# A change to a kernel

A Trainium2 kernel in Tile. Each change is traced through the code before it is run; then its result is given, and at the end why.

## The inputs

From the reference program:

~~~python
D_MODEL = 1024
BATCH = 1
SEQ = 512
DEPTH = 2
GRID_W = 64
CTX_LEN = 256
HEAD_DIM = 64
ATTN_WIDTH = D_MODEL // 2
ATTN_HEADS = ATTN_WIDTH // HEAD_DIM
KV_HEADS = ATTN_HEADS // 4
GQA_GROUP = ATTN_HEADS // KV_HEADS
Q_BLOCK = 128
ATTN_SCALE = HEAD_DIM ** -0.5
ROPE_THETA = 10000.0
ROPE_NF = HEAD_DIM // 4
DN_WIDTH = D_MODEL - ATTN_WIDTH
DN_DIM = 64
DN_HEADS = DN_WIDTH // DN_DIM
DN_SCALE = DN_DIM ** -0.5
CONV_K = 5
CHUNK = 64
N_GROUPS = 4
EXPERTS_PER_GROUP = 8
N_EXPERTS = N_GROUPS * EXPERTS_PER_GROUP
TOP_K = 2
EXPERT_FF = D_MODEL // 4
MOE_BLOCK = 128
EPS = 1e-6
PROJ_SIZES = (ATTN_WIDTH, KV_HEADS * HEAD_DIM, KV_HEADS * HEAD_DIM, 3 * DN_WIDTH, DN_WIDTH, 2 * DN_HEADS, 2 * DN_HEADS)
PROJ_DIM = sum(PROJ_SIZES)
SPLIT_IDX = tuple(int(v) for v in np.cumsum(PROJ_SIZES)[:-1])
kernel_name = "hybrid_gqa_gdn_hmoe_diffusion_trunk"
_drawn_inputs = setup_inputs
def setup_inputs(seed: int = 0) -> dict:
    key = jax.random.key(seed)
    ks = jax.random.split(key, 24)
    f32 = jnp.float32
    nrm = lambda k, shape, s: jax.random.normal(k, shape, f32) * s
    gain = lambda k, shape: 1.0 + 0.05 * jax.random.normal(k, shape, f32)
    dt = jnp.exp(jax.random.uniform(ks[10], (DEPTH, 2, DN_HEADS), f32, math.log(1e-3), math.log(1e-1)))
    return {
        "x": nrm(ks[0], (BATCH, SEQ, D_MODEL), 1.0),
        "c": nrm(ks[1], (BATCH, D_MODEL), 1.0),
        "ctx": nrm(ks[2], (BATCH, CTX_LEN, D_MODEL), 1.0),
        "c_ctx": nrm(ks[3], (D_MODEL,), 1.0),
        "ada_w": nrm(ks[4], (DEPTH, D_MODEL, 6 * D_MODEL), 0.5 * D_MODEL ** -0.5),
        "ada_b": nrm(ks[5], (DEPTH, 6 * D_MODEL), 0.01),
        "norm_mix_w": gain(ks[6], (DEPTH, D_MODEL)),
        "norm_ffn_w": gain(ks[7], (DEPTH, D_MODEL)),
        "w_in": nrm(ks[8], (DEPTH, D_MODEL, PROJ_DIM), D_MODEL ** -0.5),
        "q_norm_w": gain(ks[9], (DEPTH, HEAD_DIM)),
        "k_norm_w": gain(ks[11], (DEPTH, HEAD_DIM)),
        "conv_w": nrm(ks[12], (DEPTH, CONV_K, 3 * DN_WIDTH), CONV_K ** -0.5),
        "dn_A_log": jnp.log(jax.random.uniform(ks[13], (DEPTH, 2, DN_HEADS), f32, 1.0, 16.0)),
        "dn_dt_bias": dt + jnp.log(-jnp.expm1(-dt)),
        "dn_norm_w": gain(ks[14], (DEPTH, DN_DIM)),
        "w_out": nrm(ks[15], (DEPTH, D_MODEL, D_MODEL), D_MODEL ** -0.5),
        "rg_w": nrm(ks[16], (DEPTH, D_MODEL, N_GROUPS), D_MODEL ** -0.5),
        "rg_b": nrm(ks[17], (DEPTH, N_GROUPS), 0.01),
        "re_w": nrm(ks[18], (DEPTH, D_MODEL, N_EXPERTS), D_MODEL ** -0.5),
        "re_b": nrm(ks[19], (DEPTH, N_EXPERTS), 0.01),
        "w1": nrm(ks[20], (DEPTH, N_EXPERTS, D_MODEL, EXPERT_FF), D_MODEL ** -0.5),
        "w3": nrm(ks[21], (DEPTH, N_EXPERTS, D_MODEL, EXPERT_FF), D_MODEL ** -0.5),
        "w2": nrm(ks[22], (DEPTH, N_EXPERTS, EXPERT_FF, D_MODEL), EXPERT_FF ** -0.5),
        "final_norm_w": gain(ks[23], (D_MODEL,)),
    }
def setup_inputs(seed=0):
    import zlib
    import numpy as np
    out = dict(_drawn_inputs(seed))
    spreads = {}
    factors = {'ada_b': 3.284,
     'q_norm_w': 8.0,
     'k_norm_w': 8.0,
     'dn_norm_w': 3.62,
     'rg_b': 24.218,
     're_b': 5.218}
    for name, (base, spread) in spreads.items():
        noise = np.random.default_rng([zlib.crc32(name.encode()), seed]).standard_normal(out[name].shape)
        drawn = base * np.exp(spread * noise) if base else spread * noise
        out[name] = __import__('jax').numpy.asarray(drawn.astype(out[name].dtype))
    for name, factor in factors.items():
        out[name] = (out[name] * factor).astype(out[name].dtype)
    return out
~~~

## The kernel

This version passes the check below. Parts that the changes do not touch are left out, as marked.

~~~python
import math
from contextlib import ExitStack
import numpy as np
import concourse.bass as bass
import concourse.tile as tile
import concourse.bacc as bacc
from concourse import mybir
from concourse.bass_utils import run_bass_kernel_spmd
from concourse._compat import with_exitstack
F32 = mybir.dt.float32
F32R = mybir.dt.float32r
I32 = mybir.dt.int32
AF = mybir.ActivationFunctionType
OP = mybir.AluOpType
# ... lines 15 to 17 left out
P = 128
D = 1024
NT = 6
NCTX = 2
DEPTH = 2
NH = 8
HD = 64
# ... lines 25 to 33 left out
def const_table():
# ... lines 35 to 37 left out
    def put(name, a):
# ... lines 39 to 43 left out
        parts.append(a)
        off += a.shape[1]
    p = np.arange(P)
    put("ident", np.eye(P))
# ... lines 48 to 58 left out
    same = (p[:, None] // 64) == (p[None, :] // 64)
    put("same", same)
    put("cum0", same & (p[:, None] <= p[None, :]))
    put("cum1", same & (p[:, None] >= p[None, :]))
    hs = np.zeros((P, 2))
    hs[:64, 0] = 1.0
    hs[64:, 1] = 1.0
    put("half", hs)
    ind = np.zeros((P, 2, 64))
    ind[:64, 0] = 1.0
    ind[64:, 1] = 1.0
    put("ind", ind)
    put("id2", np.tile(np.eye(64), (2, 1)))
    put("quad", np.stack([(p // 32) % 2 == 0, (p // 32) % 2 == 1], 1).astype(np.float32))
    put("before", p[:, None] < p[None, :])
    put("ones", np.ones((P, P)))
    put("iota", np.broadcast_to(np.arange(P), (P, P)))
    put("tok", p[:, None] + 128 * np.arange(NT)[None, :])
    rows = 512 // 64
    n = np.arange(512)
    pos = np.stack([n // 64, n % 64], -1).astype(np.float32)
    inv = (np.float32(10000.0) ** (-np.arange(16, dtype=np.float32) / np.float32(16)))
    ang = pos[..., None] * inv.astype(np.float32)
    put("cos", np.cos(ang).reshape(4, P, 32).transpose(1, 0, 2))
    put("sin", np.sin(ang).reshape(4, P, 32).transpose(1, 0, 2))
    return np.ascontiguousarray(np.concatenate(parts, 1)), cols
# ... lines 85 to 92 stand in the diff
PAIRS = (((0, 0), (0, 1), (1, 0), (1, 1)), ((2, 0), (2, 1), (5, 0), (5, 1)), ((3, 0), (3, 1), (4, 0), (4, 1)))
TILE_ORDER = (0, 1, 3, 4, 2, 5)
def gc(t):
    return t * P + (4 if t >= NCTX else 0)
class Model:
    def __init__(self, ctx, tc, t):
        self.tc, self.nc, self.t = tc, tc.nc, t
        self.cp = ctx.enter_context(tc.tile_pool(name="const", bufs=1, side=L))
        self.ps = ctx.enter_context(tc.tile_pool(name="ps", bufs=1, space=PSUM))
        self.dr = ctx.enter_context(tc.tile_pool(name="dr", bufs=1, space=DRAM))
        cst = self.cp.tile([P, CST.shape[1]], F32, name="cst")
        self.nc.sync.dma_start(cst, t["cst"])
        self.C = {k: cst[:, o:o + n] for k, (o, n) in CCOL.items()}
        self.ident = self.C["ident"]
    def pool(self, name, side=R):
        return self.tc.tile_pool(name=name, bufs=1, side=side, reuse_waits="tile")
    def psA(self, name):
        return self.ps.tile([P, 512], F32, tag="a", bufs=3, name=name)
    def psC(self, name):
        return self.ps.tile([P, 512], F32, tag="c", bufs=3, name=name)
    def psS(self, name):
        return self.ps.tile([P, 1024], F32, tag="s", bufs=1, name=name)
    def rsq(self, pool, a, name):
        nc = self.nc
        n = a.shape[1]
# ... lines 118 to 120 left out
        for _ in range(3):
# ... lines 122 to 125 left out
    def bcast(self, pool, src, name, bufs=1):
# ... lines 127 to 130 left out
    def wload(self, pool, src, bufs, name, w=0):
        k, m = src.shape[1], src.shape[2]
        raw = pool.tile([P, w or k * m], F32, tag="raw", bufs=bufs, name=name)
        self.nc.sync.dma_start(raw[:, :k * m].rearrange("p (k m) -> p k m", k=k), src)
        return raw[:, :k * m].rearrange("p (k m) -> p k m", k=k)
    def mm3(self, ps, ah, al, bh, bl, nk, first=True, last=True):
        n = 0
        for k in range(nk):
            for a, b in ((ah, bh), (ah, bl), (al, bh)):
                self.nc.tensor.matmul(ps, a(k), b(k), start=(first and n == 0), stop=(last and n == 3 * nk - 1))
                n += 1
    def cond(self):
        nc, t = self.nc, self.t
        cc = self.cp.tile([P, 8, 2], F32, name="cc")
        nc.sync.dma_start(cc[:, :, 0], t["c"][0].rearrange("(p k) -> p k", k=8))
        nc.sync.dma_start(cc[:, :, 1], t["c_ctx"].rearrange("(p k) -> p k", k=8))
        th = self.cp.tile([P, 8, 2], F32, name="cth")
        nc.scalar.activation(th, cc, AF.Tanh, scale=0.5)
        nc.vector.tensor_scalar(cc, cc, 0.5, None, op0=OP.mult)
        sc = self.cp.tile([P, 8, 32], F32, name="scp")
        nc.vector.memset(sc, 0.0)
        nc.vector.scalar_tensor_tensor(sc[:, :, 0:2], th, 1.0, cc, op0=OP.add, op1=OP.mult)
        self.sc = sc
        self.md = [self.dr.tile([2, 6 * D], F32, name="md%d" % i) for i in range(DEPTH)]
    def ada_unit(self, i, c0, pool, bufs):
        nc, t = self.nc, self.t
# ... lines 157 to 170 stand in the diff
        nc.sync.dma_start(self.md[i][:, c0:c0 + UNIT], mo)
    def ada(self, i, ch, pool, bufs=3):
        for u in range(4):
            self.ada_unit(i, ch * D + u * UNIT, pool, bufs)
    def norm_mix(self, i, xsrc, pool, hpool):
        nc, t = self.nc, self.t
        nT = pool.tile([P, 8, NT * P], F32, name="nT", tag="nT", bufs=1)
        for (t0, t1) in ((0, 2), (2, 6)):
            xs = []
            for tt in range(t0, t1):
                x = pool.tile([P, D], F32, tag="xn", bufs=4, name="xn")
                nc.sync.dma_start(x, xsrc(tt))
                sq = pool.tile([P, D], F32, tag="sq", bufs=1, name="sq")
                ss = pool.tile([P, 1], F32, tag="ss", bufs=2, name="ss")
                nc.scalar.activation(sq, x, AF.Square, accum_out=ss)
                nc.vector.tensor_scalar(ss, ss, 1.0 / D, EPS, op0=OP.mult, op1=OP.add)
                r = self.rsq(pool, ss, "rx")
                nc.vector.tensor_scalar(x, x, r, None, op0=OP.mult)
                xs.append(x)
            n = (t1 - t0) * P
            for k in range(8):
                ps = self.psC("nps")
                for j, x in enumerate(xs):
                    nc.tensor.transpose(ps[:, j * P:(j + 1) * P], x.rearrange("p (q k) -> p k q", k=8)[:, k, :], self.ident)
                nc.scalar.activation(nT[:, k, t0 * P:t1 * P], ps[:, :n], AF.Copy)
# ... lines 196 to 204 left out
        hh = hpool.tile([P, 8, NT * P], F32R, name="hh")
        hl = hpool.tile([P, 8, NT * P], F32R, name="hl")
        for k in range(8):
            for v, (a, b) in ((1, (0, 256)), (0, (256, 768))):
                nc.vector.tensor_scalar(nT[:, k, a:b], nT[:, k, a:b], sw[:, v, k:k + 1], m[:, v, 0, k:k + 1], op0=OP.mult, op1=OP.add)
            nc.scalar.activation(hh[:, k, :], nT[:, k, :], AF.Copy)
            eng = nc.gpsimd if k % 3 == 2 else nc.vector
            eng.tensor_tensor(hl[:, k, :], nT[:, k, :], hh[:, k, :], op=OP.subtract)
        return hh, hl
    def mix_params(self, i, pool):
# ... lines 215 to 233 left out
        ab = pool.tile([P, 2, 16], F32, name="ab16", tag="ab16")
# ... lines 235 to 243 left out
        ps = self.psC("cw")
        nc.tensor.transpose(ps[:, :60], cr, self.ident[:60, :60])
        cw = pool.tile([P, 5, 12], F32, name="cw", tag="cw")
        nc.scalar.activation(cw, ps[:, :60], AF.Copy, scale=0.5)
        return dict(wqk=wqk, rc=rc, rs=rs, ab=ab, dw=dw, cw=cw)
    def wunit(self, i, c0, n, pool):
        nc = self.nc
        raw = self.wload(pool, self.t["w_in"][i].rearrange("(p k) n -> p k n", k=8)[:, :, c0:c0 + n], 1, "wraw", WU)
        hi = pool.tile([P, WU], F32R, tag="whi", bufs=2, name="wh")[:, :8 * n].rearrange("p (k n) -> p k n", k=8)
        lo = pool.tile([P, WU], F32R, tag="wlo", bufs=2, name="wl")[:, :8 * n].rearrange("p (k n) -> p k n", k=8)
        for h in range(2):
            ks = slice(4 * h, 4 * h + 4)
            nc.scalar.activation(hi[:, ks], raw[:, ks], AF.Copy)
            nc.gpsimd.tensor_tensor(lo[:, ks], raw[:, ks], hi[:, ks], op=OP.subtract)
        return hi, lo
    def proj_nat(self, hh, hl, wh, wl, n, tiles, evac):
        for tt in tiles:
            ps = self.psA("pn")
# ... lines 262 to 264 left out
    def proj_conv(self, i, hh, hl, wh, wl, cw, f, fl, dst, pool, bufs):
# ... lines 266 to 274 left out
        for a, b, o in segs:
            ps = self.psA("pt")
            self.mm3(ps[:, :b - a], lambda k: wh[:, k, wc], lambda k: wl[:, k, wc], lambda k: hh[:, k, a:b], lambda k: hl[:, k, a:b], 8)
            nc.scalar.activation(xin[:, o:o + b - a], ps[:, :b - a], AF.Copy)
# ... lines 279 to 284 left out
    def qk_unit(self, mp, j, g, nh, qt, pool):
        nc = self.nc
        T = NT - qt
        x = g[:, qt:, :nh * HD].rearrange("p t (h d) -> p t h d", d=HD)
        sq = pool.tile([P, NT, UNIT], F32, tag="qsq", bufs=1, name="qsq")
        s4 = sq[:, qt:, :nh * HD].rearrange("p t (h d) -> p t h d", d=HD)
        nc.scalar.activation(s4, x, AF.Square)
        ss = pool.tile([P, T, nh], F32, tag="qss%d" % (T * nh), bufs=1, name="qss")
        nc.vector.tensor_reduce(ss, s4, axis=AX.X, op=OP.add)
        sf = ss.rearrange("p t h -> p (t h)")
        nc.vector.tensor_scalar(sf, sf, 1.0 / HD, EPS, op0=OP.mult, op1=OP.add)
        r = self.rsq(pool, sf, "qr").rearrange("p (t h) -> p t h", t=T)
        nc.vector.tensor_tensor(x, x, r[:, :, :, None].to_broadcast([P, T, nh, HD]), op=OP.mult)
        for tt in range(qt, NCTX):
            xs = g[:, tt, :nh * HD].rearrange("p (h d) -> p h d", d=HD)
            nc.gpsimd.tensor_tensor(xs, xs, mp["wqk"][:, j, None, :].to_broadcast([P, nh, HD]), op=OP.mult)
        for tt in range(NCTX, NT):
            xs = g[:, tt, :nh * HD].rearrange("p (h d) -> p h d", d=HD)
            y = sq[:, tt, :nh * HD].rearrange("p (h d) -> p h d", d=HD)
            tab = lambda k: mp[k][:, j, tt - NCTX]
            for b in range(2):
                src = xs.rearrange("p h (a b f) -> p h a b f", a=2, b=2)[:, :, :, 1 - b, :]
                dst = y.rearrange("p h (a b f) -> p h a b f", a=2, b=2)[:, :, :, b, :]
                nc.vector.tensor_tensor(dst, src, tab("rs")[:, :, b, :][:, None, :, :].to_broadcast([P, nh, 2, 16]), op=OP.mult)
            nc.gpsimd.tensor_tensor(xs, xs, tab("rc").rearrange("p a b f -> p (a b f)")[:, None, :].to_broadcast([P, nh, HD]), op=OP.mult)
            nc.gpsimd.tensor_tensor(xs, xs, y, op=OP.add)
    def kv_stacks(self, qd, pool):
        nc = self.nc
# ... lines 313 to 324 stand in the diff
            n = b - a
            ps = self.psA("kt")
            for tt in range(t0, t1):
                nc.tensor.transpose(ps[:, (tt - t0) * P:(tt - t0 + 1) * P], x[:, tt, :], self.ident)
            for e in range(2):
                o, q = 64 * e, 64 * (1 - e)
                nc.scalar.activation(ka[o:o + 64, e, a:b], ps[o:o + 64, :n], AF.Copy)
                nc.scalar.activation(ka[q:q + 64, e, a:b], ps[o:o + 64, :n], AF.Copy)
                nc.vector.tensor_tensor(kb[o:o + 64, e, a:b], ps[o:o + 64, :n], ka[o:o + 64, e, a:b], op=OP.subtract)
                nc.vector.tensor_copy(kb[q:q + 64, e, a:b], kb[o:o + 64, e, a:b])
        return ka, kb, vs
    def attn_head(self, h, qs, st, nq, nk, full, pool):
        nc = self.nc
# ... lines 338 to 344 stand in the diff
            for a in range(0, K, 512):
                b = min(K, a + 512)
                nc.tensor.matmul(ps[:, a:b], qt, ka[:, g, a:b], start=True, stop=False)
# ... lines 348 to 375 stand in the diff
        nc.vector.tensor_tensor(full[o:o + 64, :n], pv[o:o + 64, :n], tmp[o:o + 64, :n], op=OP.add)
    def attn_pair(self, st, qd, atd, pr, q0, nq, nk, pool):
        nc = self.nc
        n = nq * P
        x = pool.tile([P, 4, P], F32, tag="ql", bufs=2, name="ql")
        nc.sync.dma_start(x[:, :nq], qd[:, q0:q0 + nq, pr * P:(pr + 1) * P])
        ps = self.psA("qt")
        for q in range(nq):
            nc.tensor.transpose(ps[:, q * P:(q + 1) * P], x[:, q, :], self.ident)
        qs = pool.tile([P, 2, 512], F32R, tag="qs", bufs=2, name="qs")
        for e in range(2):
            o, r = 64 * e, 64 * (1 - e)
            nc.scalar.activation(qs[o:o + 64, e, :n], ps[o:o + 64, :n], AF.Copy)
            nc.vector.tensor_tensor(qs[r:r + 64, e, :n], ps[o:o + 64, :n], qs[o:o + 64, e, :n], op=OP.subtract)
        full = pool.tile([P, 512], F32, tag="fu", bufs=1, name="fu")
        for e in range(2):
            yield from self.attn_head(2 * pr + e, qs[:, e], st, nq, nk, full, pool)
        nc.sync.dma_start(atd[:, pr, q0 * P:(q0 + nq) * P], full[:, :n])
    def delta_scalars(self, mp, ba, ss, sp, pool):
        nc = self.nc
        sh = [P, 2, NT, NH]
        nat = ba.rearrange("p t (b d h) -> p b d t h", b=2, d=2)
        beta = sp.tile(sh, F32, name="beta", tag="beta")
        gr = sp.tile(sh, F32, name="gr", tag="gr")
        tmp = pool.tile(sh, F32, name="dtmp", tag="dtmp")
        tmp2 = pool.tile(sh, F32, name="dtmp2", tag="dtmp2")
        for d in range(2):
            nc.scalar.activation(beta[:, d], nat[:, 0, d], AF.Tanh, scale=0.5)
            dtb = mp["ab"][:, 1, d * NH:(d + 1) * NH]
            nc.vector.tensor_tensor(gr[:, d], nat[:, 1, d], dtb[:, None, :].to_broadcast([P, NT, NH]), op=OP.add)
# ... lines 406 to 410 left out
        for d in range(2):
            na = mp["ab"][:, 0, d * NH:(d + 1) * NH]
            nc.vector.tensor_tensor(gr[:, d], gr[:, d], na[:, None, :].to_broadcast([P, NT, NH]), op=OP.mult)
        a = pool.tile([P, 2 * NT * NH], F32, name="ssa96", tag="ssa96")
        nc.vector.tensor_scalar(a, ss[:, :96], EPS, None, op0=OP.add)
        r = self.rsq(pool, a, "r96").rearrange("p (a t h) -> p a t h", a=2, t=NT)
        a = a.rearrange("p (a t h) -> p a t h", a=2, t=NT)
        fq = sp.tile([P, NT, NH], F32, name="fq", tag="fq")
        nc.vector.tensor_scalar(fq, r[:, 0], HD ** -0.5, None, op0=OP.mult)
        nk = sp.tile([P, NT, NH], F32, name="nk", tag="nk")
        nc.vector.tensor_tensor(nk, a[:, 1], r[:, 1], op=OP.mult)
        r2 = pool.tile([P, NT, NH], F32, name="r2", tag="r2")
# ... lines 423 to 425 left out
        pg = self.psC("pg")
        for d in range(2):
            nc.tensor.matmul(pg[:, d * 48:(d + 1) * 48], self.C["cum%d" % d], gr[:, d].rearrange("p t h -> p (t h)"), start=True, stop=True)
        nc.tensor.matmul(pg[:, 96:192], self.C["same"], gr.rearrange("p d t h -> p (d t h)"), start=True, stop=True)
        gcum = sp.tile(sh, F32, name="gcum", tag="gcum")
        flat = lambda x: x.rearrange("p d t h -> p (d t h)")
        nc.scalar.activation(flat(gcum), pg[:, :96], AF.Copy)
        nc.vector.tensor_tensor(flat(tmp), pg[:, 96:192], flat(gcum), op=OP.subtract)
        sc = sp.tile([P, 3, 2, NT, NH], F32, name="sct", tag="sct")
# ... lines 435 to 438 left out
        pe = self.psC("pe")
# ... lines 440 to 443 left out
        el = sp.tile([P, 2, 2, NT, 4], F32, name="el", tag="el")
        nc.scalar.activation(el.rearrange("p c d t r -> p (c d t r)"), pe[:, :96], AF.Exp)
        return dict(bp=beta, gr=gr, gcum=gcum, fq=fq, nk=nk, sc=sc, el=el)
    def delta_kk(self, tt, dT, need, pool):
        nc = self.nc
        res = []
        for src in ((1, 0) if need else (1,)):
            sb = pool.tile([P, 512], F32, tag="kk", bufs=2, name="kks")
            pp = [self.psC("kk%d" % e) for e in range(2)]
            for h in range(NH):
                e = h % 2
                r = 64 * e
                for c2 in range(2):
                    cc = gc(tt) + 64 * c2
                    nc.tensor.matmul(pp[e][64 * c2:64 * c2 + 64, (h // 2) * 64:(h // 2 + 1) * 64], dT[1][r:r + 64, h // 2, cc:cc + 64], dT[src][r:r + 64, h // 2, cc:cc + 64],
                                     start=True, stop=True, tile_position=(r, 64 * c2))
            for e in range(2):
                nc.scalar.activation(sb.rearrange("p (r e i) -> p e r i", e=2, i=64)[:, e], pp[e][:, :256].rearrange("p (r i) -> p r i", i=64), AF.Copy)
            res.append(sb)
        return res
    def delta_intra(self, tt, d, kk, sc, uo, ad, db, pool):
        nc = self.nc
        gx = pool.tile([P, NH, HD], F32, tag="gx", bufs=1, name="gx")
        nc.gpsimd.tensor_tensor(gx, sc["gr"][:, d, tt, :, None].to_broadcast([P, NH, HD]), self.C["run%d" % d][:, None, :].to_broadcast([P, NH, HD]), op=OP.mult)
        pg = self.psC("gb")
        nc.tensor.matmul(pg, self.C["same"], gx.rearrange("p h i -> p (h i)"), start=True, stop=True)
        dd = pool.tile([P, 512], F32, tag="dd", bufs=2, name="dd")
        d3 = dd.rearrange("p (h i) -> p h i", i=HD)
        nc.vector.tensor_tensor(d3, pg.rearrange("p (h i) -> p h i", i=HD), sc["gcum"][:, d, tt, :, None].to_broadcast([P, NH, HD]), op=OP.subtract)
        nc.vector.tensor_tensor(d3, d3, self.C["mask%d" % d][:, None, :].to_broadcast([P, NH, HD]), op=OP.min)
        nc.scalar.activation(dd, dd, AF.Exp)
        nc.gpsimd.tensor_tensor(d3, d3, sc["bp"][:, d, tt, :, None].to_broadcast([P, NH, HD]), op=OP.mult)
# ... lines 476 to 483 left out
        nc.scalar.activation(uo, u3[:, :, 32 * qb:32 * qb + 32], AF.Copy)
        ud = pool.tile([P, NH, 32], F32, tag="ud", bufs=2, name="ud")
        nc.scalar.activation(ud, u3[:, :, 0:32], AF.Copy, scale=self.C["quad"][:, 0:1])
        nc.vector.scalar_tensor_tensor(ud, u3[:, :, 32:64], self.C["quad"][:, 1:2], ud, op0=OP.mult, op1=OP.add)
        src = ud
        if d == 1:
            src = pool.tile([P, NH, 32], F32, tag="utr", bufs=1, name="utr")
            nc.vector.transpose(src, ud)
        nc.sync.dma_start(db.rearrange("h q j i -> (q j) h i"), src)
    def delta_subst(self, db, dy, pool):
# ... lines 494 to 499 left out
        for j in range(31):
# ... lines 501 to 504 left out
            nc.vector.tensor_tensor(Y[:, j + 1:32, 0:w], Y[:, j + 1:32, 0:w], T3, op=OP.subtract)
        nc.sync.dma_start(dy.rearrange("h q r c -> (h q) r c"), Y)
    def delta_merge(self, tt, d, dy, uo, xd, pool):
        nc = self.nc
        yt = pool.tile([P, NH, 32], F32, tag="yt", bufs=1, name="yt")
        yl = pool.tile([P, NH, 32], F32, tag="yl", bufs=2, name="yl")
# ... lines 511 to 513 left out
        x = pool.tile([P, NH, HD], F32, tag="xm", bufs=2, name="xm")
        for q in range(2):
            nc.scalar.activation(x[:, :, 32 * q:32 * q + 32], xb, AF.Copy, scale=self.C["quad"][:, q:q + 1])
# ... lines 517 to 519 left out
        ps = self.psC("mg1")
        for c2 in range(2):
            ra, rb = 32 * (2 * c2 + qa), 32 * (2 * c2 + qb)
            for h in range(NH):
                nc.tensor.matmul(ps[rb:rb + 32, h * 32:(h + 1) * 32], uo[ra:ra + 32, h, :], xt[ra:ra + 32, h, :], start=True, stop=True, tile_position=(ra, rb))
            nc.scalar.activation(g[rb:rb + 32, :], ps[rb:rb + 32, :256], AF.Copy, scale=-1.0)
        ps = self.psC("mg2")
        for c2 in range(2):
            ra, rb = 32 * (2 * c2 + qa), 32 * (2 * c2 + qb)
            for h in range(NH):
                nc.tensor.matmul(ps[ra:ra + 32, h * 32:(h + 1) * 32], g[rb:rb + 32, h * 32:(h + 1) * 32], xb[rb:rb + 32, h, :], start=True, stop=True, tile_position=(rb, ra))
            nc.scalar.activation(x[ra:ra + 32, :, cb], ps[ra:ra + 32, :256].rearrange("p (h i) -> p h i", h=NH), AF.Copy)
        nc.sync.dma_start(xd[tt, d], x.rearrange("p h i -> p (h i)"))
    def delta_nat(self, tt, dT, vd, need, pool):
        nc = self.nc
        res = []
        for j in ((1, 0) if need else (1,)):
            ps = self.psC("kn")
            for pr in range(4):
                nc.tensor.transpose(ps[:, pr * P:(pr + 1) * P], dT[j][:, pr, gc(tt):gc(tt) + P], self.ident)
            n = pool.tile([P, NH, HD], F32, tag="nt%d" % j, bufs=1, name="nat")
            nc.scalar.activation(n.rearrange("p h e -> p (h e)"), ps, AF.Copy)
            res.append(n)
        v = pool.tile([P, NH, HD], F32, tag="ntv", bufs=1, name="natv")
        nc.sync.dma_start(v.rearrange("p h e -> p (h e)"), vd[tt])
        return res[0], (res[1] if need else None), v
    def delta_wy(self, tt, d, nat, sc, xd, ad, o, first, need, pool):
        nc = self.nc
        kn, qn, vn = nat
        B = lambda a: a[:, :, None].to_broadcast([P, NH, HD])
        s = sc["sc"][:, :, d, tt]
        xa = pool.tile([P, NH, HD], F32, tag="xa", bufs=2, name="xa")
        nc.sync.dma_start(xa.rearrange("p h e -> p (h e)"), xd[tt, d])
        r2 = pool.tile([P, NH, 2, HD], F32, tag="r2", bufs=2, name="r2")
        if need:
            nc.sync.dma_start(r2[:, :, 1], ad[tt, d].rearrange("p (h e) -> p h e", e=HD))
        r1 = pool.tile([P, NH, 2, HD], F32, tag="r1", bufs=2, name="r1")
        nc.gpsimd.tensor_tensor(r1[:, :, 0], kn, B(s[:, 0]), op=OP.mult)
        nc.gpsimd.tensor_tensor(r1[:, :, 1], vn, B(sc["nk"][:, tt]), op=OP.mult)
        nc.gpsimd.tensor_tensor(r2[:, :, 0], kn, B(s[:, 2]), op=OP.mult)
        if need:
            qe = pool.tile([P, NH, HD], F32, tag="qe", bufs=2, name="qe")
            nc.gpsimd.tensor_tensor(qe, qn, B(s[:, 1]), op=OP.mult)
        ei = pool.tile([P, 2, 4, HD], F32, tag="ei", bufs=1, name="ei")
        for c2 in range(2):
            nc.gpsimd.tensor_tensor(ei[:, c2], self.C["id2"][:, None, :].to_broadcast([P, 4, HD]), sc["el"][:, c2, d, tt, :, None].to_broadcast([P, 4, HD]), op=OP.mult)
        z = pool.tile([P, NH, 2, HD], F32, tag="z", bufs=1, name="z")
        for q in range(2):
            ps = self.psC("z")
            for h in range(4 * q, 4 * q + 4):
                for c2 in range(2):
                    r = slice(64 * c2, 64 * c2 + 64)
                    nc.tensor.matmul(ps[r, (h % 4) * P:(h % 4 + 1) * P], xa[r, h, :], r1[r, h].rearrange("p a e -> p (a e)"), start=True, stop=True, tile_position=(64 * c2, 64 * c2))
            dst = z[:, 4 * q:4 * q + 4].rearrange("p h a e -> p (h a e)")
            if q:
                nc.vector.tensor_copy(dst, ps)
            else:
                nc.scalar.activation(dst, ps, AF.Copy)
        mt = pool.tile([P, 2, 4, HD], F32, tag="mt", bufs=MB, name="mt")
        nn = pool.tile([P, 2, 4, HD], F32, tag="nn", bufs=MB, name="nn")
        qq = pool.tile([P, 2, 4, HD], F32, tag="qq", bufs=MB, name="qq") if need else None
        def fan(name, w, lhs, rhs):
            ps = [self.psC(name + str(c2)) for c2 in range(2)]
            for h in range(NH):
                e = h % 2
                for c2 in range(2):
                    r = slice(64 * c2, 64 * c2 + 64)
                    nc.tensor.matmul(ps[c2][64 * e:64 * e + 64, (h // 2) * w:(h // 2 + 1) * w], lhs(r, h), rhs(r, h), start=True, stop=True, tile_position=(64 * c2, 64 * e))
            return [p[:, :4 * w].rearrange("p (r e) -> p r e", r=4) for p in ps]
        if need:
            pt = self.psC("qt")
            for pr in range(4):
                nc.tensor.transpose(pt[:, pr * P:(pr + 1) * P], qe[:, 2 * pr:2 * pr + 2].rearrange("p h e -> p (h e)"), self.ident)
            nc.scalar.activation(qq.rearrange("p c r e -> p r c e"), pt.rearrange("p (r c e) -> p r c e", r=4, c=2), AF.Copy)
# ... lines 594 to 600 left out
        pn = fan("nn", HD, lambda r, h: r2[r, h, 0], lambda r, h: z[r, h, 1])
        for c2 in range(2):
            nc.scalar.activation(nn[:, c2], pn[c2], AF.Copy)
        if need:
            po = self.psC("oi")
            for h in range(NH):
# ... lines 607 to 609 left out
            if first:
                nc.scalar.activation(o, po, AF.Copy)
# ... lines 612 to 614 left out
    def delta_state(self, s, S, sets, pool):
        nc = self.nc
        old = list(S)
        if any(x is not None for x in old):
            ps = self.psC("st").rearrange("p (d r e) -> p d r e", d=2, r=4)
# ... lines 620 to 632 left out
    def delta_out(self, d, st, qq, o):
        nc = self.nc
        o4 = o.rearrange("p (r e i) -> p r e i", r=4, e=2)
        ps = [self.psC("so%d" % e) for e in range(2)]
        for pr in range(4):
            for e in range(2):
                r = slice(64 * e, 64 * e + 64)
                for c2, S in st.items():
                    nc.tensor.matmul(ps[e][64 * c2:64 * c2 + 64, pr * HD:(pr + 1) * HD], qq[r, c2, pr], S[r, pr], start=True, stop=True, tile_position=(64 * e, 64 * c2))
        a, b = 64 * min(st), 64 * max(st) + 64
        for e in range(2):
            nc.vector.tensor_tensor(o4[a:b, :, e], o4[a:b, :, e], ps[e][a:b, :256].rearrange("p (r i) -> p r i", r=4), op=OP.add)
    def squares(self, f, x, ss, pool):
# ... lines 646 to 648 left out
        for tt in range(NT):
            c0 = (f // 4) * 48 + tt * 8 + (f % 4) * 2
            nc.tensor.matmul(ss[:, c0:c0 + 2], sq[:, gc(tt):gc(tt) + P], self.C["half"], start=True, stop=True)
    def value_rows(self, v, dst, pool):
        nc = self.nc
        r = pool.tile([P, NT, P], F32, tag="vr", bufs=1, name="vr")
        for a, b in ((0, 2), (2, 6)):
            ps = self.psC("vt")
            for tt in range(a, b):
                nc.tensor.transpose(ps[:, (tt - a) * P:(tt - a + 1) * P], v[:, gc(tt):gc(tt) + P], self.ident)
            nc.scalar.activation(r[:, a:b].rearrange("p t f -> p (t f)"), ps[:, :(b - a) * P], AF.Copy)
        nc.sync.dma_start(dst.rearrange("t p f -> p t f"), r)
    def delta_inverses(self, dT, sc, need, xd, ad, db, dy, pool):
        nc = self.nc
        us = {}
        def intra(b):
            for n, (tt, d) in enumerate(PAIRS[b]):
                if d == 0:
                    kk = self.delta_kk(tt, dT, need(tt), pool)
                us[tt, d] = pool.tile([P, NH, 32], F32, tag="uo", bufs=8, name="uo")
# ... lines 669 to 687 left out
    def mixed(self, tt, sc, atd, o, gd, pool):
# ... lines 689 to 692 left out
        nc.sync.dma_start(a, atd[:, :, tt * P:(tt + 1) * P])
        nc.scalar.activation(mh[:, 0:4], a, AF.Copy)
        nc.gpsimd.tensor_tensor(ml[:, 0:4], a, mh[:, 0:4], op=OP.subtract)
# ... lines 696 to 699 left out
        ss = pool.tile([P, NH], F32, tag="oss", bufs=2, name="oss")
# ... lines 701 to 708 left out
        nc.vector.tensor_tensor(o3, o3, r[:, :, None].to_broadcast([P, NH, HD]), op=OP.mult)
        nc.gpsimd.tensor_tensor(o, o, gw, op=OP.mult)
        ps = self.psC("ot")
        for k in range(4):
            nc.tensor.transpose(ps[:, k * P:(k + 1) * P], o[:, k * P:(k + 1) * P], self.ident)
        p3 = ps.rearrange("p (k n) -> p k n", k=4)
        nc.scalar.activation(mh[:, 4:8], p3, AF.Copy)
        nc.vector.tensor_tensor(ml[:, 4:8], p3, mh[:, 4:8], op=OP.subtract)
# ... lines 717 to 724 left out
    def wout_load(self, i, wp, pool):
# ... lines 726 to 728 left out
        for u in range(4):
            c = slice(u * UNIT, (u + 1) * UNIT)
            raw = self.wload(pool, t["w_out"][i].rearrange("(k p) n -> p k n", p=P)[:, :, c], 1, "oraw")
            nc.scalar.activation(hi[:, :, c], raw, AF.Copy)
            nc.gpsimd.tensor_tensor(lo[:, :, c], raw, hi[:, :, c], op=OP.subtract)
        return hi, lo
    def tail_tile(self, i, j, tt, sc, wo, xs, xsrc, vb, rw, rb, lg, atd, o, gd, h2d, pool):
        nc = self.nc
        mh, ml = self.mixed(tt, sc, atd, o[:, tt], gd, pool)
        x = xs[:, tt, :]
        nc.sync.dma_start(x, xsrc(tt))
        for n in range(2):
            c = slice(n * 512, (n + 1) * 512)
            ps = self.psA("po")
# ... lines 743 to 752 left out
        for q in range(2):
            ps = self.psC("h2t")
            for k in range(4):
                nc.tensor.transpose(ps[:, k * P:(k + 1) * P], h2.rearrange("p (q k) -> p k q", k=8)[:, 4 * q + k, :], self.ident)
            nc.scalar.activation(hT[:, 4 * q:4 * q + 4, :], ps.rearrange("p (k n) -> p k n", k=4), AF.Copy)
        ps = self.psC("lg")
# ... lines 759 to 761 left out
    def route(self, T, lg, rp, pool):
# ... lines 763 to 785 left out
        nc.vector.tensor_tensor(t4, gl, B(gm, 4), op=OP.subtract)
# ... lines 787 to 798 left out
        nc.vector.tensor_tensor(ex, es, B(m1, 8), op=OP.subtract)
# ... lines 800 to 809 left out
        pc = self.psC("pc")
        nc.tensor.matmul(pc[:, :T * 32], self.C["before"], Af, start=True, stop=True)
        pt = self.psC("ptot")
# ... lines 813 to 843 left out
        nc.gpsimd.tensor_tensor(obase, end, nov, op=OP.subtract)
# ... lines 845 to 858 left out
        nc.vector.tensor_tensor(ov, ov, eid, op=OP.subtract)
# ... lines 860 to 876 left out
        ptab = self.psA("ptab")
# ... lines 878 to 880 left out
        nc.scalar.activation(tb.rearrange("p z c -> p (z c)"), ptab[:, :3 * NC], AF.Copy)
# ... lines 882 to 904 left out
    def split(self, src, name, pool):
# ... lines 906 to 908 left out
        nc.scalar.activation(hi, src, AF.Copy)
        nc.vector.tensor_tensor(lo, src, hi, op=OP.subtract)
# ... lines 911 to 914 left out
    def expert(self, w13, w2, idx, wsl, xe, y2d, ntok, pool):
        nc = self.nc
        xh = pool.tile([P, 8, P], F32R, tag="xth", bufs=2, name="xth")
        xl = pool.tile([P, 8, P], F32R, tag="xtl", bufs=2, name="xtl")
        for q in range(2):
            ps = self.psC("xt")
            for k in range(4):
                nc.tensor.transpose(ps[:, k * P:(k + 1) * P], xe.rearrange("p (q k) -> p k q", k=8)[:, 4 * q + k, :], self.ident)
            p3 = ps.rearrange("p (k n) -> p k n", k=4)
            nc.scalar.activation(xh[:, 4 * q:4 * q + 4, :], p3, AF.Copy)
            nc.vector.tensor_tensor(xl[:, 4 * q:4 * q + 4, :], p3, xh[:, 4 * q:4 * q + 4, :], op=OP.subtract)
        pa = self.psA("pab")
        for q in range(2):
            hi, lo = self.split(w13[:, 4 * q:4 * q + 4, :].rearrange("p k n -> p (k n)"), "s13", pool)
            self.mm3(pa, lambda k: xh[:, 4 * q + k, :], lambda k: xl[:, 4 * q + k, :], lambda k: hi[:, k * 512:(k + 1) * 512], lambda k: lo[:, k * 512:(k + 1) * 512], 4,
# ... lines 930 to 934 left out
        ps = self.psC("gt")
        for j in range(2):
            nc.tensor.transpose(ps[:, j * P:(j + 1) * P], u.rearrange("p (q j) -> p j q", j=2)[:, j, :], self.ident)
        gh = pool.tile([P, 2, P], F32R, tag="gh", bufs=2, name="gh")
        gl = pool.tile([P, 2, P], F32R, tag="gl", bufs=2, name="gl")
        p3 = ps[:, :2 * P].rearrange("p (j n) -> p j n", j=2)
        nc.scalar.activation(gh, p3, AF.Copy)
        nc.vector.tensor_tensor(gl, p3, gh, op=OP.subtract)
        hi, lo = self.split(w2.rearrange("p j n -> p (j n)"), "s2", pool)
        y = pool.tile([P, D], F32, tag="ey", bufs=2, name="ey")
        py = self.psS("py")
# ... lines 946 to 949 left out
        nc.scalar.activation(y, py, AF.Copy, scale=wsl)
        nc.gpsimd.indirect_dma_start(out=y2d, out_offset=bass.IndirectOffsetOnAxis(ap=idx[:, 1, :], axis=0), in_=y, in_offset=None,
                                     bounds_check=2 * ntok - 1, oob_is_err=False)
    def experts(self, i, idx, wsl, eo, nb, h2d, y2d, ntok, xp):
        nc, tc = self.nc, self.tc
        xes = []
        for n in range(3):
            xe = xp.tile([P, D], F32, name="xe%d" % n, tag="xe%d" % n)
            nc.vector.memset(xe, 0.0)
            xes.append(xe)
# ... lines 960 to 977 left out
    def layer(self, i, xsrc, xpool, finish):
        nc, tc, t = self.nc, self.tc, self.t
        last = i == DEPTH - 1
        tiles = [tt for tt in TILE_ORDER if tt >= NCTX or not last]
# ... lines 982 to 986 left out
        vd, xd, ad = dr("vd", [NT, P, 512]), dr("xd", [NT, 2, P, 512]), dr("ad", [NT, 2, P, 512])
        db = [dr("db%d_" % b, [NH, 16, 32, 32]) for b in range(3)]
        dy = [dr("dy%d_" % b, [NH, 16, 32, 32]) for b in range(3)]
        qd, gd, atd = dr("qd", [P, NT, 768]), dr("gd", [P, NT, 512]), dr("atd", [P, 4, NT * P])
        h2d, y2d = dr("h2d", [ntok, D]), dr("y2d", [2 * ntok, D])
        with ExitStack() as lay:
# ... lines 993 to 996 left out
            with self.pool("hp") as hp:
# ... lines 998 to 1003 left out
                ba = scl.tile([P, NT, 32], F32, name="ba", tag="ba")
                dT = [mid.tile([P, 4, 772], F32, name="dT%d" % j, tag="dT%d" % j) for j in range(2)]
                with self.pool("pj") as wp:
                    def nat_unit(c0, n, pool):
                        wh, wl = self.wunit(i, c0, n, wp)
                        g = pool.tile([P, NT, UNIT], F32, tag="gev", bufs=2, name="gev")
                        def ev(tt, ps):
                            if c0 < 768:
                                nc.scalar.activation(g[:, tt], ps[:, :UNIT], AF.Copy)
                            elif need(tt):
                                self.gate(mp, ps, UNIT, g[:, tt])
                            if n > UNIT:
                                nc.scalar.activation(ba[:, tt, :], ps[:, UNIT:UNIT + 32], AF.Copy)
                        f0 = 0 if c0 in (512, 2560) else t0
                        self.proj_nat(hh, hl, wh, wl, n, range(f0, NT), ev)
                        if c0 < 512:
                            self.qk_unit(mp, 0, g, 4, t0, pool)
                            nc.sync.dma_start(qd[:, t0:, c0:c0 + UNIT], g[:, t0:])
                        elif c0 == 512:
                            self.qk_unit(mp, 1, g, 2, 0, pool)
                            nc.sync.dma_start(qd[:, :, c0:c0 + UNIT], g)
                        else:
                            nc.sync.dma_start(gd[:, t0:, c0 - 2304:c0 - 2304 + UNIT], g[:, t0:])
                    ss = self.psC("ss")
                    with self.pool("cv") as pool:
                        for u in (2, 3, 0, 1):
                            wh, wl = self.wunit(i, 768 + UNIT * u, UNIT, wp)
                            for fl in range(2):
                                f = 2 * u + fl
                                x = dT[f // 4][:, f % 4, :]
                                self.proj_conv(i, hh, hl, wh, wl, mp["cw"], f, fl, x, pool, 2)
                                self.squares(f, x, ss, pool)
                    with self.pool("q1", L) as p1:
                        with self.pool("nt") as pool:
                            nat_unit(2560, 288, pool)
                            sc = self.delta_scalars(mp, ba, ss, scl, p1)
                            self.delta_inverses(dT, sc, need, xd, ad, db, dy, p1)
                            for c0 in (512, 0, 256, 2304):
                                nat_unit(c0, UNIT, pool)
                        with self.pool("vc") as pool:
                            for u in (4, 5):
                                wh, wl = self.wunit(i, 768 + UNIT * u, UNIT, wp)
                                for fl in range(2):
                                    f = 2 * u + fl
                                    v = pool.tile([P, 772], F32, tag="vf", bufs=1, name="vf")
                                    self.proj_conv(i, hh, hl, wh, wl, mp["cw"], f, fl, v, pool, 1)
                                    self.value_rows(v, vd[:, :, (f - 8) * P:(f - 7) * P], pool)
            op = left.enter_context(self.pool("oo", L))
            o = op.tile([P, NT, 512], F32, name="o", tag="o")
            with self.pool("at") as pool:
# ... lines 1054 to 1069 stand in the diff
                        for tt, d in PAIRS[b]:
# ... lines 1071 to 1078 stand in the diff
                                if S[d] is not None:
                                    before[cs[d], d] = S[d]
                            if step < 11:
                                self.delta_state(step, S, sets, p2)
                            if step % 2:
                                for d in range(2):
                                    tt = cs[d] // 2
# ... lines 1086 to 1095 stand in the diff
                rw = pool.tile([P, 8, 36], F32, name="rw", tag="rw")
                nc.sync.dma_start(rw[:, :, 0:4], t["rg_w"][i].rearrange("(p k) n -> p k n", k=8))
                nc.sync.dma_start(rw[:, :, 4:36], t["re_w"][i].rearrange("(p k) n -> p k n", k=8))
                rb = pool.tile([P, 36], F32, name="rb", tag="rb")
                nc.sync.dma_start(rb[:, 0:4], t["rg_b"][i:i + 1, :].to_broadcast([P, 4]))
                nc.sync.dma_start(rb[:, 4:36], t["re_b"][i:i + 1, :].to_broadcast([P, 32]))
                lg = scl.tile([P, T, 36], F32, name="lg", tag="lg")
                vt = mid.tile([P, 4, 772], F32, name="vt", tag="dT0").rearrange("p a b -> p (a b)")
                vb, vnow = {nm: vt[:, n * D:(n + 1) * D] for n, nm in enumerate(("g2", "m3", "s4"))}, None
                for tt in tiles:
                    v = 1 if tt < NCTX else 0
                    if v != vnow:
                        vnow = v
                        for nm, ch in (("g2", 2), ("m3", 3), ("s4", 4)):
                            nc.sync.dma_start(vb[nm], self.md[i][v:v + 1, ch * D:(ch + 1) * D].to_broadcast([P, D]))
                        wf = self.bcast(pool, t["norm_ffn_w"][i:i + 1, :], "h2", bufs=2)
                        nc.vector.scalar_tensor_tensor(vb["s4"], vb["s4"], 1.0, wf, op0=OP.add, op1=OP.mult)
                    self.tail_tile(i, tt - t0, tt, sc, wo, xs, xsrc, vb, rw, rb, lg, atd, o, gd, h2d, pool)
            left.close()
            with self.pool("rp", L) as rp, self.pool("xp", R) as xp:
                idx, wsl, eo, nb = self.route(T, lg, rp, xp)
                self.experts(i, idx, wsl, eo, nb, h2d, y2d, ntok, xp)
        with self.pool("cb", L) as pool:
            g5 = {v: self.bcast(pool, self.md[i][v:v + 1, 5 * D:6 * D], "g5%d" % v) for v in ((0,) if last else (0, 1))}
            for tt in range(t0, NT):
                j = tt - t0
# ... lines 1122 to 1127 left out
    def run(self):
        nc, tc, t = self.nc, self.tc, self.t
        self.cond()
        xd = self.dr.tile([NT * P, D], F32, name="xd1")
        src0 = lambda tt: t["ctx"][0, tt * P:(tt + 1) * P, :] if tt < NCTX else t["x"][0, (tt - NCTX) * P:(tt - NCTX + 1) * P, :]
        src1 = lambda tt: xd[tt * P:(tt + 1) * P, :]
        sb = lambda st: (lambda: st.enter_context(self.pool("xs")))
# ... lines 1135 to 1142 left out
        with ExitStack() as st:
            self.layer(0, src0, sb(st), fin0)
        with ExitStack() as st:
            self.layer(1, src1, sb(st), fin1)
# ... lines 1147 to 1161 left out
~~~

## The check

Each version is built for the chip and then run in the instruction-level simulator with its race detector on. The run must end, and the outputs must be finite and agree with the reference within bounds. A version can fail by a data race, a semaphore race, a deadlock, NaN or inf, wrong values, a read of memory that it has not written, or a refusal by the build. The simulator fills memory that was never written with NaN and refuses most reads of bytes that still belong to an earlier tile. Tile gives a tile its slot at its first write; tiles of one tag take their slots in the order in which the code first writes them, while other ready work may be reordered; a deadlock over slots is found when the kernel is built.

## Change 1, to the kernel above

~~~diff
--- before.py
+++ after.py
@@ -85,8 +85,8 @@
 CST, CCOL = const_table()
 NOV = 12
 NC = NE + NOV
-MB = 6
-FILL = 5
+MB = 5
+FILL = 4
 L, R = "left", "right"
 D0 = list(range(12))
 D1 = [3, 2, 1, 0] + list(range(11, 3, -1))
@@ -157,14 +157,14 @@
         ab = pool.tile([2, UNIT], F32, tag="ab", bufs=1, name="ab")
         nc.sync.dma_start(ab, t["ada_b"][i:i + 1, c0:c0 + UNIT].to_broadcast([2, UNIT]))
         raw = self.wload(pool, t["ada_w"][i].rearrange("(p k) n -> p k n", k=8)[:, :, c0:c0 + UNIT], bufs, "araw")
-        ps = self.psA("aps")
+        ps = self.psC("aps")
         for r in range(2):
             for g in range(4):
                 k = 4 * r + g
                 nc.tensor.matmul(ps[32 * g:32 * g + 32, :UNIT], self.sc[:, k, :], raw[:, k, :], start=(r == 0), stop=(r == 1), tile_position=(0, 32 * g))
         s4 = pool.tile([P, UNIT], F32, tag="s4", bufs=2, name="s4")
         nc.scalar.activation(s4, ps[:, :UNIT], AF.Copy)
-        ps2 = self.psA("aps2")
+        ps2 = self.psC("aps2")
         nc.tensor.matmul(ps2[:2, :UNIT], self.C["sel2"], s4, start=True, stop=True)
         mo = pool.tile([2, UNIT], F32, tag="mo", bufs=1, name="mo")
         nc.vector.tensor_tensor(mo, ps2[:2, :UNIT], ab, op=OP.add)
@@ -313,12 +313,12 @@
         ka = pool.tile([P, 2, NT * P], F32R, name="ka", tag="ka")
         kb = pool.tile([P, 2, NT * P], F32R, name="kb", tag="kb")
         vs = pool.tile([P, NT, 2, P], F32R, name="vs", tag="vs")
-        v = pool.tile([P, NT, P], F32, tag="pp", bufs=5, name="vl")
+        v = pool.tile([P, NT, P], F32, tag="pp", bufs=3, name="vl")
         nc.sync.dma_start(v, qd[:, :, 640:768])
         v4 = v.rearrange("p t (g d) -> p t g d", g=2)
         nc.scalar.activation(vs[:, :, :, 0:HD], v4, AF.Copy)
         nc.gpsimd.tensor_tensor(vs[:, :, :, HD:P], v4, vs[:, :, :, 0:HD], op=OP.subtract)
-        x = pool.tile([P, NT, P], F32, tag="pp", bufs=5, name="xl")
+        x = pool.tile([P, NT, P], F32, tag="pp", bufs=3, name="xl")
         nc.sync.dma_start(x, qd[:, :, 512:640])
         for (t0, t1) in ((0, 2), (2, 6)):
             a, b = t0 * P, t1 * P
@@ -338,7 +338,9 @@
         ka, kb, vs = st
         g = h // 4
         K = nk * P
-        pn = []
+        n = nq * P
+        ph = pool.tile([P, 6, 512], F32R, tag="ph", bufs=1, name="ph")
+        pl = pool.tile([P, 6, 512], F32R, tag="pl", bufs=1, name="pl")
         for q in range(nq):
             ps = self.psS("sc")
             qt = qs[:, q * P:(q + 1) * P]
@@ -348,28 +350,24 @@
                 nc.tensor.matmul(ps[:, a:b], qt, kb[:, g, a:b], start=False, stop=True)
             mx = pool.tile([P, 1], F32, tag="mx", bufs=3, name="mx")
             nc.vector.tensor_reduce(mx, ps[:, :K], axis=AX.X, op=OP.max, negate=True)
-            p = pool.tile([P, NT * P], F32, tag="pp", bufs=5, name="pp")
+            p = pool.tile([P, NT * P], F32, tag="pp", bufs=3, name="pp")
             sm = pool.tile([P, 1], F32, tag="sm", bufs=3, name="sm")
             nc.scalar.activation(p[:, :K], ps[:, :K], AF.Exp, bias=mx, accum_out=sm)
             nc.vector.reciprocal(sm, sm)
             nc.scalar.activation(p[:, :K], p[:, :K], AF.Copy, scale=sm)
-            pn.append(p)
-            if q % 2:
-                yield
-        n = nq * P
+            for k0 in range(0, nk, 3):
+                k1 = min(nk, k0 + 3)
+                ps = self.psA("ptr")
+                for kt in range(k0, k1):
+                    nc.tensor.transpose(ps[:, (kt - k0) * P:(kt - k0 + 1) * P], p[:, kt * P:(kt + 1) * P], self.ident)
+                p3 = ps[:, :(k1 - k0) * P].rearrange("p (k n) -> p k n", n=P)
+                nc.scalar.activation(ph[:, k0:k1, q * P:(q + 1) * P], p3, AF.Copy)
+                nc.vector.tensor_tensor(pl[:, k0:k1, q * P:(q + 1) * P], p3, ph[:, k0:k1, q * P:(q + 1) * P], op=OP.subtract)
+            yield
         pv = self.psA("pv")
         for kt in range(nk):
-            ps = self.psA("ptr")
-            for q in range(nq):
-                nc.tensor.transpose(ps[:, q * P:(q + 1) * P], pn[q][:, kt * P:(kt + 1) * P], self.ident)
-            ph = pool.tile([P, 512], F32R, tag="ph", bufs=2, name="ph")
-            pl = pool.tile([P, 512], F32R, tag="pl", bufs=2, name="pl")
-            nc.scalar.activation(ph[:, :n], ps[:, :n], AF.Copy)
-            nc.vector.tensor_tensor(pl[:, :n], ps[:, :n], ph[:, :n], op=OP.subtract)
-            nc.tensor.matmul(pv[:, :n], vs[:, kt, g, :], ph[:, :n], start=(kt == 0), stop=False)
-            nc.tensor.matmul(pv[:, :n], vs[:, kt, g, :], pl[:, :n], start=False, stop=(kt == nk - 1))
-            if kt % 3 == 2:
-                yield
+            nc.tensor.matmul(pv[:, :n], vs[:, kt, g, :], ph[:, kt, :n], start=(kt == 0), stop=False)
+            nc.tensor.matmul(pv[:, :n], vs[:, kt, g, :], pl[:, kt, :n], start=False, stop=(kt == nk - 1))
         o = 64 * (h % 2)
         tmp = pool.tile([P, 512], F32, tag="pvt", bufs=1, name="pvt")
         nc.scalar.activation(tmp[o:o + 64, :n], pv[64 - o:128 - o, :n], AF.Copy)
@@ -1054,16 +1052,16 @@
                 st = self.kv_stacks(qd, pool)
                 work = ([(pr, 0, 2, 2) for pr in range(4)] if not last else []) + [(pr, 2, 4, 6) for pr in range(4)]
                 adas = [(i, c) for c in range(2 * D, 6 * D, UNIT)] + ([(i + 1, c) for c in range(0, 2 * D, UNIT)] if not last else [])
-                def filler():
-                    while work or adas:
-                        gen = self.attn_pair(st, qd, atd, *work.pop(0), pool) if work else (None,)
-                        for _ in gen:
-                            yield
-                        for _ in range(3):
-                            if adas:
-                                self.ada_unit(*adas.pop(0), pool, 1)
-                                yield
-                fill = filler()
+                def attention():
+                    for w in work:
+                        yield from self.attn_pair(st, qd, atd, *w, pool)
+                fill = attention()
+                def more(n, m):
+                    for _ in range(n):
+                        next(fill, None)
+                    for _ in range(m):
+                        if adas:
+                            self.ada_unit(*adas.pop(0), pool, 1)
                 with self.pool("q2", L) as p2:
                     S, sets, before, step = [None, None], {}, {}, 0
                     for b in range(3):
@@ -1071,8 +1069,7 @@
                             if d == 0:
                                 nat = self.delta_nat(tt, dT, vd, need(tt), p2)
                             sets[tt, d] = self.delta_wy(tt, d, nat, sc, xd, ad, o[:, tt], d == 0, need(tt), p2)
-                            for _ in range(FILL):
-                                next(fill, None)
+                            more(FILL, 2)
                         while step < 12 and all((od[step] // 2, d) in sets for d, od in ((0, D0), (1, D1))):
                             cs = (D0[step], D1[step])
                             for d in range(2):
@@ -1086,10 +1083,8 @@
                                     if need(tt):
                                         self.delta_out(d, {c % 2: before[c, d] for c in (2 * tt, 2 * tt + 1) if (c, d) in before}, sets[tt, d][2], o[:, tt])
                             step += 1
-                            next(fill, None)
                 ow = left.enter_context(self.pool("ow", L))
-                for _ in fill:
-                    pass
+                more(99, 99)
                 wo = self.wout_load(i, ow, ow)
             xs = xpool().tile([P, NT, D], F32, name="xs", tag="xs")
             with self.pool("op") as pool:
~~~

### Trace

1. The hunks, in order.
- `MB` 6 to 5: slots of tags "mt", "nn", "qq" in pool "q2". `FILL` 5 to 4.
- `ada_unit`: `aps` and `aps2` move from PSUM tag "a" to tag "c" (both `bufs=3`).
- `kv_stacks`: tag "pp" goes from 5 to 3 slots for `vl` and `xl`.
- `attn_head`: `ph` and `pl` become `[P, 6, 512]`, one slot each per head. Transposes move into the q loop, grouped by 3 key tiles. One `yield` per q. `pv` matmuls lose their yields.
- `layer`: `filler` becomes `attention` plus `more(n, m)`. `more(FILL, 2)` follows each `delta_wy`, the per-step `next(fill)` goes, and `more(99, 99)` drains.

2. `MB`: which sets are live? `mt` and `nn` are allocated once per `delta_wy`, and `qq` too where `need` holds. `D0 = 0..11`, `D1 = [3,2,1,0,11,...,4]`. A step runs when sets `(D0[step]//2, 0)` and `(D1[step]//2, 1)` both exist. The hunk context places the `while` at the level of `for tt, d in PAIRS[b]`, so it runs once per b, after four `delta_wy` calls.
- b=0 allocates (0,0), (0,1), (1,0), (1,1). Step 0 needs (0,0), (1,1). Step 2 needs (1,0), (0,1). Steps 0 to 3 run. Step 4 needs (2,0), which is absent. All four sets are spent.
- b=1 allocates (2,0), (2,1), (5,0), (5,1), allocations 5 to 8. Step 4 needs (2,0) and `D1[4]=11`, so (5,1). Steps 4 and 5 run. Step 6 needs (3,0) and `D1[6]=9`, so (4,1), both absent. (2,1) and (5,0) stay unread until `D0[10]=10` gives (5,0) and `D1[10]=5` gives (2,1), at steps 10 and 11.
- b=2 allocates (3,0), (3,1), (4,0), (4,1), allocations 9 to 12. Step 6 needs (3,0) and (4,1). Step 8 needs (4,0) and (3,1).

3. Count at b=2. When (4,1) is first written, the holders of tag "nn" are (2,1), (5,0), (3,0), (3,1), (4,0). That makes five, and (4,1) is the sixth. The count of 6 agrees with the passing `MB = 6`. With 5 slots, can any holder be released before (4,1) is written?
- (3,0) is read at step 6, in `self.delta_state(step, S, sets, p2)`, and at step 7. (3,1) and (4,0) are read at steps 8 and 9, (2,1) and (5,0) at steps 10 and 11.
- Tile may reorder ready work, so the question is whether the d=0 chain can finish steps 6 and 7 without (4,1). `delta_state` takes one tile, `ps = self.psC("st").rearrange("p (d r e) -> p d r e", d=2, r=4)`, for both directions.
- That tile has tag "c". Tiles of one tag are first written in the order in which the code writes them, so step 6's `st` is first written after every "c" tile of `delta_wy(4,1)`: `z`, `qt`, the `fan` tiles, `oi`, and now `aps` and `aps2` of the `more` call.

4. Does that ordering close a cycle? In `delta_wy(4,1)`, `need(4)` holds, since tile 4 is at or above `NCTX`.
- `pt = self.psC("qt")` is released only after `nc.scalar.activation(qq.rearrange(...), pt...)`. That write needs a "qq" slot. In layer 0, "qq" is held by the same five sets, read in `delta_out` through `sets[tt, d][2]`.
- `pn = fan("nn", ...)` takes two "c" tiles, released only by `nc.scalar.activation(nn[:, c2], pn[c2], AF.Copy)`, which needs an "nn" slot.
- `qt`, `nn0` and `nn1` therefore pin all three "c" slots, unless the `mt` fan in the omitted lines 594 to 600 stalls sooner.
- `oi`, `aps`, and step 6's `st` then get no "c" slot. Step 6 cannot run, so the "nn" of (3,0) is not read, and step 7's `delta_out`, which uses `psC("so%d")`, cannot release "qq" of (3,0).
- The reads of `mt` and `nn` inside `delta_state` stand in omitted lines 620 to 632. The "qq" half of the cycle rests on printed lines: `delta_out` reads `qq[r, c2, pr]` into "c" tiles that come after `qt`, `nn0` and `nn1`.
- If `nn` found a slot, `qt` alone would pin one of three slots. "nn" has the same five holders, though, and `sets` carries it to the state steps.
The sixth allocation waits on a release that waits on it. This is a deadlock over slots, found at build.

5. Slot placement does not help. In ring order, allocation 11, (4,0), would take the slot of allocation 6, (2,1), which is held until step 11, so the stall only comes earlier.

6. Space, which could refuse the build before that. Per partition:
- "pp": 768×4 = 3072 B, 5 to 3 slots, −6144 B.
- "ph" and "pl": formerly 2×2048 B each, 8192 B. Now 12288 B each, 24576 B, +16384 B.
- "mt", "nn", "qq": 512×4 = 2048 B each, one slot fewer, −6144 B.
Net +4096 B while "at" and "q2" overlap. The total cannot be formed from the printed lines.

7. New transposes. With `nk=6`, k0 = 0 and 3 each write 384 columns of a 512-column bank. With `nk=2`, k0=0, k1=2 gives 256 columns. `ph[:, k0:k1, q*P:(q+1)*P]` is `[P,3,128]`, matching `p3`. The subtract has one PSUM input, which the Trainium skill ("PSUM — Partial Sum Buffer") allows for VectorE. `pv` reads `ph[:, kt, :n]` for kt < nk, with `n = nq*P`, all written in the q loop. Rebinding `ps` to "ptr" follows the last read of the score tile, and the next q rebinds it with `psS`.

8. Tags across yields.
- "pp": `vl` and `xl` take 2 of 3 slots and are read inside `kv_stacks`. Each `p` is consumed before its `yield`.
- "a": `qt` in `attn_pair` is drained into `qs` before the heads start, and `pv` is drained before the head returns. No "a" tile spans a yield.
- "ph" with one slot: the next head's first write follows this head's `pv` matmuls in code order, so it is released in time.
- `ada_unit` on "c": `aps` is read into `s4`, `aps2` into `mo`, both within the call, and `ss` was spent in `delta_scalars`.

9. Drain. Layer 0 yields 4×2×2 + 4×2×4 = 48 times, and the 12 `more(4, 2)` calls make 48 `next` calls. The tail of the last pair runs in `more(99, 99)`. The 24 ada units are used up by 12×2. Layer 1 has 32 yields and 16 units. `md` is complete before the tail reads it.

10. Weighing. The attention rewrite, the move to tag "c" and the drain all close. `MB = 5` leaves six live sets for five slots at `PAIRS[2]`, on every schedule, with tag "c" order blocking the reordering that could free one. A space refusal from +4096 B is possible but not shown. The forecast is a slot deadlock found when layer 0 is built.

Verdict before the run: it deadlocks (chance of passing: 5 in 100).

### Result

The version deadlocked.

~~~text
DeadlockException: Deadlock detected!
Tile ab_7250 (needed by I-7251, InstDMACopy from kernel.py::158) is waiting for a slot of tag 'ab' (without tag= or offset=, a tile's tag is its name) of pool 'at' (bufs=1); all of that tag's slots are held by ab_7230.
Tile araw_7252 (needed by I-7253, InstDMACopy from kernel.py::134) is waiting for a slot of tag 'raw' of pool 'at' (bufs=1); all of that tag's slots are held by araw_7232.
Tile qq_7049 (needed by I-7055, InstActivation from kernel.py::591) is waiting for a slot of tag 'qq' (without tag= or offset=, a tile's tag is its name) of pool 'q2' (bufs=5); all of that tag's slots are held by qq_5337, qq_5610, qq_6234, qq_6505, qq_6778.
Tile nn0_7078 (needed by I-7080, InstMatmult from kernel.py::585) is waiting for a slot of tag 'c' of pool 'ps' (bufs=3); all of that tag's slots are held by mq0_7056, mq1_7057, qt_7050.
Tile mt_7047 (needed by I-7074, InstTensorTensor from kernel.py::596) is waiting for a slot of tag 'mt' (without tag= or offset=, a tile's tag is its name) of pool 'q2' (bufs=5); all of that tag's slots are held by mt_5335, mt_5608, mt_6232, mt_6503, mt_6776.
If the tiles on a line above must be live at the same time, raise bufs= for their tag or give some of them another tag.
  line 1153, in kernel: with tile.TileContext(nc) as tc:
~~~

## Why change 1 failed

Another version passed the same check. Against the failing version:

~~~diff
--- before.py
+++ after.py
@@ -85,7 +85,7 @@
 CST, CCOL = const_table()
 NOV = 12
 NC = NE + NOV
-MB = 5
+MB = 6
 FILL = 4
 L, R = "left", "right"
 D0 = list(range(12))
@@ -551,12 +551,12 @@
         r2 = pool.tile([P, NH, 2, HD], F32, tag="r2", bufs=2, name="r2")
         if need:
             nc.sync.dma_start(r2[:, :, 1], ad[tt, d].rearrange("p (h e) -> p h e", e=HD))
-        r1 = pool.tile([P, NH, 2, HD], F32, tag="r1", bufs=2, name="r1")
+        r1 = pool.tile([P, NH, 2, HD], F32, tag="r1", bufs=1, name="r1")
         nc.gpsimd.tensor_tensor(r1[:, :, 0], kn, B(s[:, 0]), op=OP.mult)
         nc.gpsimd.tensor_tensor(r1[:, :, 1], vn, B(sc["nk"][:, tt]), op=OP.mult)
         nc.gpsimd.tensor_tensor(r2[:, :, 0], kn, B(s[:, 2]), op=OP.mult)
         if need:
-            qe = pool.tile([P, NH, HD], F32, tag="qe", bufs=2, name="qe")
+            qe = pool.tile([P, NH, HD], F32, tag="qe", bufs=1, name="qe")
             nc.gpsimd.tensor_tensor(qe, qn, B(s[:, 1]), op=OP.mult)
         ei = pool.tile([P, 2, 4, HD], F32, tag="ei", bufs=1, name="ei")
         for c2 in range(2):
~~~

`MB = 5` gives tags "mt", "nn" and "qq" five slots, while six sets must be live. The `while step < 12` loop runs after the four `delta_wy` calls of each `b`. After `PAIRS[1]`, steps 4 and 5 run, but (2,1) and (5,0) are first used at step 10 (`D1[10] = 5`, `D0[10] = 10`). `PAIRS[2]` adds (3,0), (3,1), (4,0), (4,1): two plus four is six. The message lists five holders each for "qq" and "mt".

The rule comes from the message and the slot rule of the check: a tile gets its slot at its first write, and tiles of one tag are first written in code order. `nc.scalar.activation(qq.rearrange(...), pt...)` finds no slot for `qq_7049`, so `qt_7050` stays in tag "c". The write of `mt_7047` waits too, which likely pins `mq0_7056` and `mq1_7057`; those lines are left out. All three "c" slots are held, so `nn0_7078` waits. The later `psC("st")` and `psC("so%d" % e)`, needed to release old sets, come behind it. `ab` and `araw` likely wait because `aps` now takes tag "c".

The passing kernel had the same order, protected by `MB = 6`. Restoring `MB = 6` supplies the sixth slot and cures the cycle. The passing version also lowers `r1` and `qe` from two slots to one. That frees 4096 + 2048 = 6144 B per partition, the amount the three added slots take (3 × 2048 B), and it gives no slot to any tag named in the message.

On a chip. The build stops while the instructions are being ordered, so no program exists and nothing reaches a chip.

The trace in hindsight. Steps 2 and 3 decided it: six live sets against five slots, with tag "c" order blocking step 6. Step 4 named `qt`, `nn0`, `nn1` as the "c" holders, hedged on the left-out `mt` fan. The message settles the hedge: the holders are `qt_7050`, `mq0_7056`, `mq1_7057`, and `nn0` waits. Step 5 is right that placement does not help, but its ring-order case, "allocation 11, (4,0), would take the slot of allocation 6", is not what happened. Slots come from whichever is free, and the message shows the stall at the sixth live set. The reads in `delta_state` rested on left-out lines. The build reported no space refusal before the deadlock, and the passing version has the same net +4096 B. The version with `MB = 6` passed with the attention rewrite, tag move and drain in place.

To carry over. When `bufs` is lowered for a tag whose tiles are kept in a dict such as `sets` and read steps later, run the consumption order (`PAIRS`, `D0`, `D1`) by hand and count the peak of live tiles. Then check whether the releasing reads need a PSUM tag that the stalled writer pins.
